# A change to a kernel

A Trainium2 kernel in raw Bass. Each change is traced through the code before it is run; then its result is given, and at the end why.

## The inputs

From the reference program:

~~~python
D_MODEL = 1024
BATCH = 1
SEQ = 128
DEPTH = 2
DEC_BATCH = 1
DEC_SEQ = 1024
PAST_LEN = 256
GRID_W = 64
N_EVEN = (DEPTH + 1) // 2
N_ODD = DEPTH // 2
MOD_CHUNKS = 6
EPS = 1e-6
CONV_DIM = D_MODEL // 2
CONV_W = 3
N_Q_HEADS = 8
N_KV_HEADS = 2
GQA_GROUP = N_Q_HEADS // N_KV_HEADS
HEAD_DIM = (D_MODEL // 2) // N_Q_HEADS
WINDOW = 128
ATTN_BLOCK = 128
ROPE_BASE = 10000.0
AB_IN = 3 * CONV_DIM + (N_Q_HEADS + 2 * N_KV_HEADS) * HEAD_DIM
AB_OUT = CONV_DIM + N_Q_HEADS * HEAD_DIM
GLA_HEADS = 4
GLA_DK = (D_MODEL // 2) // GLA_HEADS
GLA_DV = D_MODEL // GLA_HEADS
GLA_RANK = 16
GLA_GATE_NORM = 16.0
GLA_CHUNK = 64
GLA_IN = 2 * GLA_HEADS * GLA_DK + 2 * GLA_HEADS * GLA_DV + 2 * GLA_RANK
D_FF = 4 * D_MODEL
NEG_INF = -1e30
kernel_name = 'hybrid_diffusion_conv_swa_gla_step'
_drawn_inputs = setup_inputs
def setup_inputs(seed: int = 0) -> dict:
    key = jax.random.key(seed)
    ks = jax.random.split(key, 24)
    f32 = jnp.float32
    def nrm(k, shape, s):
        return jax.random.normal(k, shape, f32) * s
    return {
        'x_prompt': nrm(ks[0], (BATCH, SEQ, D_MODEL), 1.0),
        'x_sample': nrm(ks[1], (DEC_BATCH, DEC_SEQ, D_MODEL), 1.0),
        'cache_k': nrm(ks[2], (DEC_BATCH, N_EVEN, PAST_LEN, N_KV_HEADS, HEAD_DIM), 1.0),
        'cache_v': nrm(ks[3], (DEC_BATCH, N_EVEN, PAST_LEN, N_KV_HEADS, HEAD_DIM), 1.0),
        'state_fwd': nrm(ks[4], (DEC_BATCH, N_ODD, GLA_HEADS, GLA_DK, GLA_DV), 0.5),
        'state_bwd': nrm(ks[5], (DEC_BATCH, N_ODD, GLA_HEADS, GLA_DK, GLA_DV), 0.5),
        'c': nrm(ks[6], (DEC_BATCH, D_MODEL), 1.0),
        'c_ctx': nrm(ks[7], (D_MODEL,), 1.0),
        'mod_w': nrm(ks[8], (DEPTH, D_MODEL, MOD_CHUNKS * D_MODEL), D_MODEL ** -0.5),
        'mod_b': nrm(ks[9], (DEPTH, MOD_CHUNKS * D_MODEL), 0.02),
        'norm_g': 1.0 + nrm(ks[10], (DEPTH, 4, D_MODEL), 0.05),
        'ab_w_in': nrm(ks[11], (N_EVEN, D_MODEL, AB_IN), D_MODEL ** -0.5),
        'conv_w': nrm(ks[12], (N_EVEN, CONV_W, CONV_DIM), CONV_W ** -0.5),
        'attn_sink': nrm(ks[13], (N_EVEN, N_Q_HEADS), 1.0),
        'ab_w_out': nrm(ks[14], (N_EVEN, AB_OUT, D_MODEL), AB_OUT ** -0.5),
        'gla_w_in': nrm(ks[15], (N_ODD, D_MODEL, GLA_IN), D_MODEL ** -0.5),
        'gla_gate_w': nrm(ks[16], (N_ODD, 2, GLA_RANK, GLA_HEADS * GLA_DK), GLA_RANK ** -0.5),
        'gla_gate_b': nrm(ks[17], (N_ODD, 2, GLA_HEADS * GLA_DK), 0.1),
        'gla_norm_g': 1.0 + nrm(ks[18], (N_ODD, GLA_DV), 0.05),
        'gla_w_out': nrm(ks[19], (N_ODD, GLA_HEADS * GLA_DV, D_MODEL), (GLA_HEADS * GLA_DV) ** -0.5),
        'mlp_w1': nrm(ks[20], (DEPTH, D_MODEL, D_FF), D_MODEL ** -0.5),
        'mlp_w2': nrm(ks[21], (DEPTH, D_FF, D_MODEL), D_FF ** -0.5),
    }
def setup_inputs(seed=0):
    import zlib
    import numpy as np
    out = dict(_drawn_inputs(seed))
    spreads = {}
    factors = {'cache_k': 3.552,
     'cache_v': 3.131,
     'state_fwd': 25.86,
     'state_bwd': 29.274,
     'attn_sink': 8.0,
     'gla_norm_g': 8.595}
    for name, (base, spread) in spreads.items():
        noise = np.random.default_rng([zlib.crc32(name.encode()), seed]).standard_normal(out[name].shape)
        drawn = base * np.exp(spread * noise) if base else spread * noise
        out[name] = __import__('jax').numpy.asarray(drawn.astype(out[name].dtype))
    for name, factor in factors.items():
        out[name] = (out[name] * factor).astype(out[name].dtype)
    return out
~~~

## The kernel

This version passes the check below. Parts that the changes do not touch are left out, as marked.

~~~python
from contextlib import ExitStack, contextmanager
import numpy as np
import concourse.bass as bass
from concourse import mybir
ALU = mybir.AluOpType
ACT = mybir.ActivationFunctionType
F32 = mybir.dt.float32
F32R = mybir.dt.float32r
U8 = mybir.dt.uint8
AX_X = mybir.AxisListType.X
P = 128
D = 1024
DC = D // P
TILES = 9
TOK = TILES * P
GROUPS = 3
GT = TILES // GROUPS
GN = GT * P
LAT = TOK - P
EPS = 1e-6
KINDS = 6
CONV = D // 2
CC = CONV // P
HD = 64
# ... lines 25 to 29 left out
DV = 256
RANK = 16
ZR = 2 * RANK
GLA_IN = 3104
GATE_NORM = 16.0
LEVELS = [64, 32, 16, 8, 4, 2, 1]
# ... lines 36 to 41 stand in the diff
class Tally:
    def __init__(self, start=()):
        self.n = dict(start)
        self.i = None
        self.per = {}
    def last(self, sem, lag=0):
        v = self.n.get(sem.name, 0) - lag
        if self.i is not None and self.per.get(sem.name, 0):
            v = self.i * self.per[sem.name] + v
        return v
    def next(self, sem, n=1):
        self.n[sem.name] = self.n.get(sem.name, 0) + n
        return self.last(sem)
    add = next
# ... lines 56 to 58 left out
        before = dict(self.n)
# ... lines 60 to 67 left out
def build(nc, io):
    base = 16512
    Q = TILES * D * 4
    RA, RB, RC, RD = (base + i * Q for i in range(4))
    RW = base + 4 * Q
    PANEL = D * 4
    RS = RW + 3 * SLOTS * PANEL
# ... lines 75 to 84 stand in the diff
        return at(name, [P, TILES, chunks, P], dt, r)
    conv_f = at("conv_f", [P, CC, TOK], F32, RD)
    conv_lo = at("conv_lo", [P, CC, TOK], F32R, RD)
    conv_hi = at("conv_hi", [P, CC, TOK], F32R, RD + Q // 2)
    at_hi = [at(f"at_hi{g}", [P, CC, GN], F32R, RC + 8 * 4 * GN * g) for g in range(GROUPS)]
    at_lo = [at(f"at_lo{g}", [P, CC, GN], F32R, RC + 8 * 4 * GN * g + 16 * GN) for g in range(GROUPS)]
    q_t = at("q_t", [P, 4, TOK], F32, RB)
    k_t = at("k_t", [P, TOK], F32, RB + 18432)
# ... lines 93 to 111 left out
    v_n = at("v_n", [P, TILES, P], F32, RB + 23040)
# ... lines 113 to 124 left out
    HG = DC * GN * 4
# ... lines 126 to 131 left out
    h0 = [pair_of(f"h0{n}", [P] + hg, RA + HG * n, RC + HG * n) for n in range(GROUPS)]
# ... lines 133 to 141 left out
    p_lo = [at(f"p_lo{s}", [P, DC, P], F32R, RW + 2 * PANEL * order4[s]) for s in range(SLOTS)]
    p_hi = [at(f"p_hi{s}", [P, DC, P], F32R, RW + 2 * PANEL * order4[s] + PANEL) for s in range(SLOTS)]
# ... lines 144 to 173 left out
    vec2 = at("vec2", [P, P], F32, k + 1536)
    mods = at("mods", [P, 2, KINDS, DC, 2], F32, k + 2048)
    sink = at("sink", [P, 8], F32, k + 2880)
    eps = at("eps", [P, 1], F32, k + 2912)
    one1 = at("one1", [P, 1], F32, k + 2944)
    junk_n = at("junk_n", [P, D], mybir.dt.bfloat16, k + 3104)
    st_n = at("st_n", [P, 2, 4, 4, TILES], F32, k + 5152)
    assert k + 6592 <= nc.sbuf_usable_end
    rows1 = at("rows1", [P, P], F32, RS)
    rows2 = at("rows2", [P, P], F32, RS + 512)
# ... lines 184 to 186 left out
    with ExitStack() as ctx:
        ps = ctx.enter_context(nc.psum_tensor("ps", [P, 8, 512], F32))
        psf = ps[:, :, :].rearrange("p b n -> p (b n)")
# ... lines 190 to 196 stand in the diff
        cond_turned = sem("cond_turned")
        mod_turned = sem("mod_turned")
        mod_added = sem("mod_added")
        unit_done = [sem(f"unit_done{i}") for i in range(UNIT_BANKS)]
        unit_read = [sem(f"unit_read{i}") for i in range(UNIT_BANKS)]
# ... lines 202 to 204 left out
        v_turned = sem("v_turned")
# ... lines 206 to 208 left out
        first_in = [sem(f"first_in{i}") for i in range(GROUPS)]
        mod_rows = sem("mod_rows")
# ... lines 211 to 213 left out
        vec_turned = sem("vec_turned")
        vec_copied = sem("vec_copied")
        csil_ready = sem("csil_ready")
        mods_ready = sem("mods_ready")
# ... lines 218 to 221 left out
        pan_lo = sem("pan_lo")
# ... lines 223 to 231 left out
        pre_root = sem("pre_root")
        x_new = sem("x_new")
        xn_ready = sem("xn_ready")
        tr_done = sem("tr_done")
        tr_read = sem("tr_read")
        h_ready = sem("h_ready")
# ... lines 238 to 303 left out
        N_CONST = 6
        O_BANK, TURN_BANK, ROWS_BANK, ROPE_BANK, KC_BANK = 3, 3, 2, 7, 5
        ROUNDS = 2 * KINDS - 2
        LATE = ROUNDS * DC
        IN_PANELS = 2 + 4 + 3 * CC
# ... lines 309 to 316 stand in the diff
        MIXED = [(g, part) for g in range(GROUPS) for part in (1, 0)]
        MIX_CHUNKS = tuple(range(CC, DC)) + tuple(range(CC))
# ... lines 319 to 329 left out
        def pair_of_unit(u):
            return u - CONV_UNIT if u >= CONV_UNIT else None
# ... lines 332 to 335 left out
            return psf[:, (4 + 2 * u) * 512:(6 + 2 * u) * 512]
        def weights(p):
# ... lines 338 to 344 stand in the diff
            mod_unit += [CONV_UNIT + s] * ((2, 2, 0) if last else (0, 2, 2) if late_burst else (2, 1, 1))[s % 3]
        assert len(mod_unit) == LATE
# ... lines 347 to 358 stand in the diff
            half = r % 2
            return x[:, P + 512 * half:P + 512 * (half + 1)], slice(512 * half, 512 * (half + 1))
        def reads(u):
            return unit_read[u % UNIT_BANKS], u // UNIT_BANKS + 1
# ... lines 363 to 387 left out
        def act_makes_hi(g, c):
            return g > 0 and c % 3 == 2
# ... lines 390 to 392 left out
        def _(sp):
# ... lines 394 to 421 left out
            def in_panel(p):
                w_in = io["ab_w_in"][0]
                if p < 2:
                    feed([(0, P, 0, DC, columns(w_in[:, 4 * CONV:4 * CONV + 2 * P], p))], p % 3)
                elif p < 6:
                    qw = w_in[:, 3 * CONV:4 * CONV].rearrange("(k p) (u j n) -> u j p k n", p=P, u=2, n=HD)
                    feed([(0, P, HD * u, HD * (u + 1), qw[u, p - 2]) for u in range(2)], p % 3)
                else:
                    i, part = divmod(p - 6, 3)
                    part = (1, 2, 0)[part]
                    feed([(0, P, 0, DC, columns(w_in[:, part * CONV:(part + 1) * CONV], i))], p % 3)
            def late_mod(k):
                if k >= MODS:
                    sp.wait_ge(modp_used, FIRST_USED + k - MODS + 1)
                layer, kind = divmod(k // DC + 2, KINDS)
# ... lines 437 to 463 stand in the diff
                sp.dma_start(dst, src).then_inc(rope_in, 16)
            for dst, src in ((kc_n[:], io["cache_k"][0, 0].rearrange("(t p) h d -> p t (h d)", p=P)),
                             (v_c[:], io["cache_v"][0, 0].rearrange("(t p) h d -> p t (h d)", p=P)),
# ... lines 467 to 473 stand in the diff
                        late_mod(k + MODS)
            for p in range(3):
                feed(out_rows(0, out_chunk(0, p)))
            sp.wait_ge(modp_used, FIRST_USED + LATE)
            sp.sem_inc(pan_used, 1)
            feed(out_rows(0, out_chunk(0, 3)))
            def load_x(layer, n):
                if layer == 0:
                    if n == 0:
                        sp.dma_start(xt[0][:, 0, :], io["x_prompt"][0]).then_inc(x_loaded[0], 16)
                        sp.dma_start(xt[0][:, 1:3, :], io["x_sample"][0, 0:2 * P].rearrange("(t p) d -> p t d", p=P)).then_inc(
# ... lines 485 to 559 left out
                    out.append(("M", tile, level))
# ... lines 561 to 584 left out
            return e_ready, factor_at[("M" if kind == "g" else kind, tile, level)] + 1
# ... lines 586 to 661 left out
        def _(act):
# ... lines 663 to 671 left out
            def own(ins):
                ins.then_inc(act_own, 1)
                act.wait_ge(act_own, T.next(act_own))
# ... lines 675 to 679 left out
            def turn_take(bank, g, layer, kind, c, hi=None):
                act.wait_ge(tr_done, T.next(tr_done))
                n = turned[0]
                turned[0] += 1
                if n >= 2:
                    act.wait_ge(h_ready, n - 1)
                for out in ([h32[n % 2][:]] if hi is None else [h32[n % 2][:], hi]):
                    for lo, up, cond in conds(g):
                        last = nc.scalar.activation(out[:, lo * P:up * P], ps[:, bank, lo * P:up * P], ACT.Identity,
                                                    bias=mods[:, layer, kind, c, cond:cond + 1],
                                                    scale=mods[:, layer, kind + 1, c, cond:cond + 1])
                last.then_inc(tr_read, 1)
# ... lines 692 to 716 stand in the diff
                    nc.scalar.activation(dst, src, ACT.Copy, scale=1.0 if p < 2 else HD ** -0.5).then_inc(unit_read[b], 1)
                    return
                i, part = divmod(p - 6, 3)
                if part == 1:
                    if i:
                        act.wait_ge(conv_y, i)
                    else:
                        act.wait_ge(u_clear, 1)
                    if n == 0:
                        nc.scalar.activation(u_cv[:, 1:P + 1], ps[:, b, 0:P], ACT.Copy)
                        nc.scalar.activation(u_cv[:, P + 3:GN + 3], ps[:, b, P:GN], ACT.Copy).then_inc(unit_read[b], 1)
                    else:
                        nc.scalar.activation(u_cv[:, GN * n + 3:GN * (n + 1) + 3], src, ACT.Copy).then_inc(unit_read[b], 1)
                    return
                if part == 2:
                    act.wait_ge(conv_u, GROUPS * i + n + 1)
# ... lines 733 to 756 stand in the diff
                for u in range(2):
                    act.wait_ge(s_max, 2 * p + u + 1)
                    nc.scalar.activation(wide(out[u])[:, 0:n], s_bank(u)[:, 0:n], ACT.Exp, bias=x[:, 1, u:u + 1],
                                         accum_out=x[:, 2, u:u + 1])
                    head = p % 4 + 4 * u
                    nc.scalar.activation(x[:, 3, u:u + 1], sink[:, head:head + 1], ACT.Exp,
                                         bias=x[:, 1, u:u + 1]).then_inc(s_exp, 1)
# ... lines 764 to 769 left out
            def output_take(p):
                b, j = divmod(p, 4)
                act.wait_ge(pv_ready, p + 1)
                nc.scalar.activation(q_t[:, j, b * P:(b + 1) * P], ps[:, O_BANK, 2 * P:3 * P], ACT.Copy).then_inc(ao_taken, 1)
            def mixed_hi(i):
                g, part = MIXED[i]
                cols = slice(GN * g, GN * (g + 1))
                if part == 0:
                    act.wait_ge(conv_m, GROUPS * (CC - 1) + g + 1)
                    act.wait_ge(cache_out, 32)
                    nc.scalar.activation(conv_hi[:, :, cols], conv_f[:, :, cols], ACT.Copy).then_inc(mix_hi, 1)
                else:
                    if g:
                        act.wait_ge(ao_taken, PAIRS)
                    nc.scalar.activation(at_hi[g][:], q_t[:, :, cols], ACT.Copy).then_inc(mix_hi, 1)
            split = [0]
            def panel_hi(pieces=1, width=P):
                s = split[0] % SLOTS
                split[0] += 1
                panel_split_hi(s, pieces, width)
            for u in range(UNITS):
                p, n = divmod(u, GROUPS)
                pair = pair_of_unit(u)
                for q in rows_after(u):
                    late_rows(q)
                if pair is not None:
# ... lines 796 to 802 stand in the diff
                if u == UNITS - 3:
# ... lines 804 to 814 stand in the diff
                    nc.scalar.activation(kc_t[:], ps[:, KC_BANK, 0:2 * P], ACT.Copy)
                    nc.scalar.activation(k_out[:], ps[:, KC_BANK, 2 * P:3 * P], ACT.Copy).then_inc(kc_read, 1)
                    act.wait_ge(kc_read, 1)
                    act.dma_start(io["new_cache_k"][0, 0].rearrange("s h d -> s (h d)"), k_out[:]).then_inc(cache_out, 16)
                    act.dma_start(io["new_cache_v"][0, 0].rearrange("s h d -> s (h d)"), v_n[:, 0, :]).then_inc(cache_out, 16)
            output_take(PAIRS - 1)
            def post_square(layer, part, g, t):
                slot = OUT_SLOTS[g][t] if part == 0 else t
                act.wait_ge(acc_done[slot], T.next(acc_done[slot]))
                i = 3 * g + t
                own(nc.scalar.activation(junk_n[:], acc(slot), ACT.Square, scale=1.0 / 32, accum_out=st_n[:, layer, 2 * part, 0, i:i + 1]))
                nc.scalar.activation(st_n[:, layer, 2 * part, 1, i:i + 1], st_n[:, layer, 2 * part, 0, i:i + 1], ACT.Sqrt,
                                     bias=eps[:, 0:1]).then_inc(post_root, 1)
            def pre_square(layer, part, g):
                for t in range(GT):
# ... lines 830 to 834 left out
                    own(nc.scalar.activation(junk_n[:], xt[layer][:, i, :], ACT.Square, scale=1.0 / 32,
                                             accum_out=st_n[:, layer, 2 * part + 1, 0, i:i + 1]))
# ... lines 837 to 1088 left out
                    exp_factor("M", tile, level)
# ... lines 1090 to 1161 left out
        def _(dve):
            T = Tally()
            V = nc.vector
            def own(ins):
                ins.then_inc(dve_own, 1)
                dve.wait_ge(dve_own, T.next(dve_own))
            V.memset(ones[:], 1.0).then_inc(dve_set, 1)
            V.memset(eps[:], EPS).then_inc(dve_set, 1)
            V.memset(csil[:], 0.0).then_inc(dve_set, 1)
            dve.sem_inc(sq_ready, 2)
            T.add(sq_ready, 2)
            def split_lo(s, width=P):
# ... lines 1174 to 1186 stand in the diff
                turned[0] += 1
                dve.wait_ge(tr_read, T.next(tr_read))
# ... lines 1189 to 1196 stand in the diff
            dve.wait_ge(vec_copied, 2)
            for layer in range(2):
# ... lines 1199 to 1224 stand in the diff
                V.tensor_tensor(m, x, m, ALU.add).then_inc(mod_added, 1)
            def rope(r):
# ... lines 1227 to 1230 left out
                V.tensor_tensor(rt2[:], ps[:, ROPE_BANK, :], sinT[:, cols], ALU.mult).then_inc(rope_read, 1)
                own(V.tensor_tensor(x, x, cosT[:, cols], ALU.mult))
                dve.wait_ge(rope_read, r + 1)
                V.tensor_tensor(x, x, rt2[:], ALU.add).then_inc(rope_done, 1)
# ... lines 1235 to 1299 left out
            for u in range(UNITS):
# ... lines 1301 to 1304 left out
                if pair is not None:
                    maxima(pair)
                if pair is not None:
                    normalise(pair)
                if rope_after(u) is not None:
# ... lines 1310 to 1316 stand in the diff
                if u == UNITS - 2:
                    mixed_lo(0)
# ... lines 1319 to 1322 left out
            dve.wait_ge(mod_added, ROUNDS)
# ... lines 1324 to 1327 left out
            last.then_inc(mods_ready, 1)
            def post_add(layer, part, g, t):
                i = 3 * g + t
                r = st_n[:, layer, 2 * part, 2, i:i + 1]
                dve.wait_ge(post_root, T.next(post_root))
# ... lines 1333 to 1539 left out
                    scale("M", tile, level)
# ... lines 1541 to 1612 left out
        def _(pe):
            T = Tally()
            M = nc.tensor
            def turn(out, in_):
                n = in_.shape[0]
                return M.transpose(out, in_, ident[0:n, 0:n])
            pe.wait_ge(cond_in, 48)
            turn(ps[:, COND_BANK, 0:2 * DC], rows3[:]).then_inc(cond_turned, 1)
            rings = [0]
            def first_turn(g, c):
                b = TURN_RING[rings[0] % RING]
                if rings[0] >= RING:
                    pe.wait_ge(tr_read, rings[0] - RING + 1)
                rings[0] += 1
# ... lines 1627 to 1672 stand in the diff
                    last = turn(ps[:, TURN_BANK, i * P:(i + 1) * P], mod_r[:, i * P:(i + 1) * P])
                last.then_inc(mod_turned, 1)
                turns_late[0] = q + 1
            outputs, turns_late = [0], [0]
            def scores(p):
                b, j = divmod(p, 4)
                if p == 0:
                    for u in range(CONV_UNIT):
                        pe.wait_ge(*reads(u))
# ... lines 1682 to 1686 left out
                own = own_tiles(b)
# ... lines 1688 to 1690 left out
                for c0, first, m in runs:
                    for u in range(2):
                        rows = slice(HD * u, HD * (u + 1))
# ... lines 1694 to 1705 left out
            def output(p):
# ... lines 1707 to 1713 left out
                for i, (what, x) in enumerate(values):
                    for u in range(2):
                        cols = slice(HD * u, HD * (u + 1))
                        v = v_c[:, x, cols] if what == "ctx" else v_n[:, x, cols]
                        last = M.matmul(ps[cols, O_BANK, 2 * P:3 * P], v, weights(p)[1][u][:, i, :], start=(i == 0),
# ... lines 1719 to 1721 left out
            ahead = [(g, c) for g in range(GROUPS) for c in range(DC)]
            def turn_ahead():
# ... lines 1724 to 1758 stand in the diff
                for k in mods_after(u):
# ... lines 1760 to 1768 stand in the diff
                        last = turn(ps[:, ROPE_BANK, i * P:(i + 1) * P], v_t[:, (GT * n + i) * P:(GT * n + i + 1) * P])
                    last.then_inc(v_turned, 1)
                if u == 15:
                    pe.wait_ge(att_in, 64)
                    turn(ps[:, KC_BANK, 0:P], kc_n[:, 0, :])
                    turn(ps[:, KC_BANK, P:2 * P], kc_n[:, 1, :])
                    turn(ps[:, KC_BANK, 2 * P:3 * P], k_t[:, 0:P]).then_inc(kc_turned, 1)
                r = rope_after(u)
                if r is not None:
                    if r == 0:
                        pe.wait_ge(rope_in, 48)
                        pe.wait_ge(v_read, GROUPS)
                    else:
# ... lines 1782 to 1788 stand in the diff
                c = MIX_CHUNKS[c]
                if c < CC:
# ... lines 1791 to 1794 left out
            def next_panel():
                s = split[0] % SLOTS
                split[0] += 1
                pe.wait_ge(pan_lo, T.next(pan_lo))
# ... lines 1799 to 1833 left out
            def gate_chunk(bank, layer, kind, q):
                if bank in banks:
                    pe.wait_ge(banks[bank][0], banks[bank][1])
                for j in range(4):
                    c = 4 * (q % 2) + j
                    mm = turn(ps[:, bank, j * P:(j + 1) * P], mods[:, layer, kind, c, q // 2:q // 2 + 1].broadcast_to([P, P]))
# ... lines 1840 to 1842 left out
            def out_stage(layer, lhs):
                def bank_free(slot):
                    if layer == 0 and slot == 0 and acc_uses[slot] == 0:
                        pe.wait_ge(mod_added, ROUNDS)
# ... lines 1847 to 1850 left out
                for p in range(OP_PANELS):
# ... lines 1852 to 1859 left out
                        turn_o(TILES - 2 + p)
                    if layer and p == 4:
# ... lines 1862 to 1868 stand in the diff
                            banks[b] = (acc_read[GT], acc_uses[GT])
                    for k in turned_with(p):
                        turn_chunk(k % 2, k)
            def up(layer, g, i):
                b = i % 2
                s = next_panel()
                pe.wait_ge(up_read[b], T.next(up_read[b]))
# ... lines 1876 to 1878 left out
                for c in range(DC):
                    for w, x in ((p_hi, hi), (p_hi, lo), (p_lo, hi)):
                        mm = M.matmul(ps[:, b, 0:GN], w[s][:, c, :], x[:, c, :], start=(c == 0 and x is hi and w is p_hi),
# ... lines 1882 to 2037 left out
                    pe.wait_ge(xt_ready, factor_at[("M", tile, level)] + 1)
# ... lines 2039 to 2125 left out
def kernel(**inputs):
# ... lines 2127 to 2131 left out
    io = {name: nc.dram_tensor(name, a.shape, mybir.dt.from_np(a.dtype), kind="ExternalInput").ap()
          for name, a in arrays.items()}
    for name, shape in _OUTS:
        io[name] = nc.dram_tensor(name, shape, F32, kind="ExternalOutput").ap()
    for name in ("x_scratch", "og_scratch"):
        io[name] = nc.dram_tensor(name, (TILES, P, D), F32, kind="Internal").ap()
# ... lines 2138 to 2140 left out
~~~

## The check

Each version is built for the chip and then run in the instruction-level simulator with its race detector on. The run must end, and the outputs must be finite and agree with the reference within bounds. A version can fail by a data race, a semaphore race, a deadlock, NaN or inf, wrong values, a read of memory that it has not written, or a refusal by the build. The simulator fills memory that was never written with NaN and refuses most reads of bytes that still belong to an earlier tile.

## Change 1, to the kernel above

~~~diff
--- before.py
+++ after.py
@@ -36,6 +36,7 @@
 SLOTS = 4
 UNIT_BANKS = 2
 MODS = 5
+STEPS = 4
 MOD_ROWS = 32
 PARTS = 6
 BAND = 1e30
@@ -75,10 +76,16 @@
     RK = RS + 9248
     def at(name, shape, dt, offset):
         return nc.alloc_sbuf_tensor_at(name, shape, dt, offset=offset)
-    x_in = at("x_in", [P, TILES, D], F32, RB)
-    mod_w = [at(f"mod_w{i}", [P, 2 * D], F32, (RA, RC)[i // 4] + 8192 * (i % 4)) for i in range(DC)]
+    x_at = [RD + 3 * D * 4, RB + 28672, RB + 32768] + [RD + D * 4 * i for i in range(GT)] + [RB + 4608 + D * 4 * i for i in range(GT)]
+    x_in = [at(f"x_in{i}", [P, D], F32, o) for i, o in enumerate(x_at)]
+    x_pair = at("x_pair", [P, 2, D], F32, x_at[1])
+    x_group = [None] + [at(f"x_group{g}", [P, GT, D], F32, x_at[GT * g]) for g in range(1, GROUPS)]
+    MOD_HALF = DC // 2 * 512 * 4
+    mod_w = [[at(f"mod_w{s}{i}", [P, DC // 2, 2, 256], F32, o) for i, o in enumerate(x)]
+             for s, x in enumerate(((RA + 12288, RA + 12288 + MOD_HALF), (RC + 12288, RC + 12288 + MOD_HALF),
+                                    (RA + 28672, RC + 28672), (RA + 12288, RA + 12288 + MOD_HALF)))]
     mod_p = [at(f"mod_p{i}", [P, D], F32, RW + (6 + i) * PANEL) for i in range(MODS)]
-    mod_a = at("mod_a", [P, 512], F32, RW + 11 * PANEL)
+    mod_a = at("mod_a", [P, P], F32, RW + 11 * PANEL)
     mod_r = at("mod_r", [P, 256], F32, RW + 11 * PANEL + 2048)
     csil = at("csil", [P, DC, MOD_ROWS], F32, RW + 11 * PANEL + 3072)
     def acts(name, dt, r, chunks=DC):
@@ -190,7 +197,7 @@
         def sem(name):
             return ctx.enter_context(nc.semaphore(name))
         const_in = sem("const_in")
-        mod_landed = [sem(f"mod_landed{i}") for i in range(DC)]
+        mod_landed = [sem(f"mod_landed{i}") for i in range(STEPS)]
         modp_landed = [sem(f"modp_landed{i}") for i in range(MODS)]
         modp_used = sem("modp_used")
         cond_in = sem("cond_in")
@@ -309,8 +316,9 @@
         UNITS = IN_PANELS * GROUPS
         CONV_UNIT = 6 * GROUPS
         PAIRS = 4 * TILES
-        FIRST_USED = DC
-        TURN_RING = (5, 6, 7, 3)
+        FIRST_USED = STEPS
+        FIRST_UNITS = 3 * GROUPS
+        TURN_RING = (5, 6, 7)
         RING = len(TURN_RING)
         TURN_MODS, COND_BANK = 4, 4
         PIECES = 2 * GROUPS
@@ -338,7 +346,15 @@
             return (prob_0, prT_0) if p < 4 else (prob, prT)
         def wide(x):
             return x[:, :, :].rearrange("p t n -> p (t n)")
-        mod_unit = [u for u in range(2, CONV_UNIT) for _ in range(2)]
+        def unit_at(u):
+            return (u % 3, u // 3) if u < FIRST_UNITS else divmod(u, GROUPS)
+        def unit_of(p, n):
+            return 3 * n + p if p < 3 else GROUPS * p + n
+        def unit_bank(u):
+            return (0, 1, 3)[u % 3] if u < FIRST_UNITS else u % UNIT_BANKS
+        mod_unit = [u for u in range(2, 6) for _ in range(2)]
+        for u in range(FIRST_UNITS, CONV_UNIT):
+            mod_unit += [u] * (3 if u < 15 else 2)
         for s in range(UNITS - CONV_UNIT):
             late_burst = s // 3 % 3 == 2
             last = s >= UNITS - CONV_UNIT - 3
@@ -347,12 +363,9 @@
         def mods_after(u):
             return [k for k in range(LATE) if mod_unit[k] == u]
         def rows_after(u):
-            return [q for q in range(ROUNDS) if mod_unit[DC * q + DC - 1] + 1 == u]
+            return [q for q in range(ROUNDS) if max(mod_unit[DC * q + DC - 1] + 1, FIRST_UNITS) == u]
         def rope_after(u):
-            at_unit = {8: 0, 9: 1}
-            for j in range(4):
-                at_unit[10 + 3 * j] = 2 + 2 * j
-                at_unit[11 + 3 * j] = 3 + 2 * j
+            at_unit = {11 + r: r for r in range(10)}
             return at_unit.get(u)
         def rope_piece(r):
             x = k_t[:] if r < 2 else q_t[:, (r - 2) // 2, :]
@@ -437,27 +450,29 @@
                 b = k % DC
                 src = io["mod_w"][layer][P * b:P * (b + 1), kind * D:(kind + 1) * D]
                 sp.dma_start(mod_p[k % MODS][:], src).then_inc(modp_landed[k % MODS], 16)
-            def first_mod(b):
-                sp.dma_start(mod_w[b][:], io["mod_w"][0][P * b:P * (b + 1), 0:2 * D]).then_inc(mod_landed[b], 16)
+            def first_mod(s):
+                if s == STEPS - 1:
+                    sp.wait_ge(modp_used, 1)
+                for i in range(2):
+                    rows = slice(512 * i, 512 * (i + 1))
+                    for kind in range(2):
+                        src = io["mod_w"][0][rows, kind * D + 256 * s:kind * D + 256 * (s + 1)].rearrange("(b p) n -> p b n", p=P)
+                        sp.dma_start(mod_w[s][i][:, :, kind, :], src).then_inc(mod_landed[s], 16)
             def first_x(n):
                 if n == 0:
-                    sp.dma_start(x_in[:, 0, :], io["x_prompt"][0]).then_inc(first_in[0], 16)
-                    sp.dma_start(x_in[:, 1:3, :], io["x_sample"][0, 0:2 * P].rearrange("(t p) d -> p t d", p=P)).then_inc(
+                    sp.dma_start(x_in[0][:], io["x_prompt"][0]).then_inc(first_in[0], 16)
+                    sp.dma_start(x_pair[:], io["x_sample"][0, 0:2 * P].rearrange("(t p) d -> p t d", p=P)).then_inc(
                         first_in[0], 16)
                 else:
-                    sp.dma_start(x_in[:, 3 * n:3 * n + 3, :], io["x_sample"][0, GN * n - P:GN * (n + 1) - P].rearrange(
+                    sp.dma_start(x_group[n][:], io["x_sample"][0, GN * n - P:GN * (n + 1) - P].rearrange(
                         "(t p) d -> p t d", p=P)).then_inc(first_in[n], 16)
             first_x(0)
+            for s in range(STEPS):
+                first_mod(s)
+                if s < 3:
+                    in_panel(s)
             first_x(1)
-            for b in range(3):
-                first_mod(b)
             first_x(2)
-            for b in range(3, 6):
-                first_mod(b)
-            in_panel(0)
-            for b in range(6, DC):
-                first_mod(b)
-            in_panel(1)
             for k in range(MODS):
                 late_mod(k)
             for dst, src in ((cosT[:], io["c_cos"]), (sinT[:], io["c_sin"]), (rot[:], io["c_rot"])):
@@ -467,7 +482,9 @@
                              (band[:, 0, :], io["c_band"][:, 0, :]), (band[:, 2, :], io["c_band"][:, 1, :])):
                 sp.dma_start(dst, src).then_inc(att_in, 16)
             for u in range(UNITS):
-                if u % GROUPS == 0 and u // GROUPS + 2 < IN_PANELS:
+                if 6 <= u < 8:
+                    in_panel(u - 3)
+                if u >= FIRST_UNITS and u % GROUPS == 0 and u // GROUPS + 2 < IN_PANELS:
                     in_panel(u // GROUPS + 2)
                 for k in mods_after(u):
                     if k + MODS < LATE:
@@ -692,25 +709,28 @@
             def panel_split_hi(s, pieces=1, width=P):
                 act.wait_ge(pan_in[s], T.next(pan_in[s], 16 * pieces))
                 nc.scalar.activation(p_hi[s][:, :, 0:width], p_raw[s][:, :, 0:width], ACT.Copy).then_inc(pan_hi, 1)
-            def first_square(g):
-                for t in range(GT):
-                    i = GT * g + t
-                    if t == 0:
-                        act.wait_ge(first_in[g], 32 if g == 0 else 16)
-                    own(nc.scalar.activation(junk_n[:], x_in[:, i, :], ACT.Square, scale=1.0 / 32,
-                                             accum_out=st_n[:, 1, 3, 0, i:i + 1]))
-                    nc.scalar.activation(st_n[:, 1, 3, 1, i:i + 1], st_n[:, 1, 3, 0, i:i + 1], ACT.Sqrt,
-                                         bias=eps[:, 0:1]).then_inc(pre_root, 1)
+            def first_square(i):
+                if i % GT == 0:
+                    act.wait_ge(first_in[i // GT], 16 if i else 32)
+                own(nc.scalar.activation(junk_n[:], x_in[i][:], ACT.Square, scale=1.0 / 32,
+                                         accum_out=st_n[:, 1, 3, 0, i:i + 1]))
+                nc.scalar.activation(st_n[:, 1, 3, 1, i:i + 1], st_n[:, 1, 3, 0, i:i + 1], ACT.Sqrt,
+                                     bias=eps[:, 0:1]).then_inc(pre_root, 1)
+            def first_rows(s):
+                act.wait_ge(modp_used, s + 1)
+                if s:
+                    act.wait_ge(mod_turned, s)
+                nc.scalar.activation(mod_a[:], ps[:, ROWS_BANK, 0:P], ACT.Copy).then_inc(mod_rows, 1)
             def late_rows(q):
                 act.wait_ge(modp_used, FIRST_USED + DC * (q + 1))
                 if q:
-                    act.wait_ge(mod_turned, 1 + q)
+                    act.wait_ge(mod_turned, STEPS + q)
                 nc.scalar.activation(mod_r[:], ps[:, ROWS_BANK, 0:256], ACT.Copy).then_inc(mod_rows, 1)
             def unit_take(u):
-                p, n = divmod(u, GROUPS)
+                p, n = unit_at(u)
                 b = u % UNIT_BANKS
                 cols = slice(GN * n, GN * (n + 1))
-                src = ps[:, b, 0:GN]
+                src = ps[:, unit_bank(u), 0:GN]
                 act.wait_ge(unit_done[b], u // UNIT_BANKS + 1)
                 if p < 6:
                     dst = k_t[:, cols] if p == 0 else v_t[:, cols] if p == 1 else q_t[:, p - 2, cols]
@@ -733,24 +753,31 @@
                 elif i:
                     act.wait_ge(conv_m, GROUPS * (i - 1) + n + 1)
                 nc.scalar.activation(c_cv[:, cols], src, ACT.Copy).then_inc(unit_read[b], 1)
-            for g in range(GROUPS):
-                first_square(g)
-            panel_split_hi(0)
-            act.wait_ge(modp_used, DC)
-            nc.scalar.activation(mod_a[:], ps[:, ROWS_BANK, :], ACT.Copy).then_inc(mod_rows, 1)
-            act.wait_ge(mods_ready, 1)
             def first_take(g, c):
                 turn_take(TURN_RING[(DC * g + c) % RING], g, 0, 0, c, h0[g][0][:, c, :] if act_makes_hi(g, c) else None)
-            for c in range(DC):
-                first_take(0, c)
+            for i in range(GT):
+                first_square(i)
+            for s in range(STEPS):
+                if s < 3:
+                    panel_split_hi(s, pieces=2 if s == 2 else 1)
+                first_rows(s)
+                act.wait_ge(mods_ready, s + 1)
+                for c in (2 * s, 2 * s + 1):
+                    first_take(0, c)
+            for i in range(GT, 2 * GT):
+                first_square(i)
+            for u in range(3):
+                unit_take(u)
             for c in range(DC):
                 first_take(1, c)
-            panel_split_hi(1)
-            unit_take(0)
-            for c in range(DC):
+                if c in (1, 3, 5):
+                    first_square(2 * GT + c // 2)
+            for c in range(RING):
                 first_take(2, c)
-                if c == RING - 1:
-                    unit_take(1)
+            for u in range(3, 6):
+                unit_take(u)
+            for c in range(RING, DC):
+                first_take(2, c)
             def exps(p):
                 x = smx[:, p % 2]
                 out, n = weights(p)[0], pair_width(p)
@@ -796,7 +823,7 @@
                     exps(pair)
                 if pair:
                     output_take(pair - 1)
-                if u >= UNIT_BANKS:
+                if u >= 6:
                     unit_take(u)
                 if pair is not None:
                     turned_weights(pair)
@@ -804,11 +831,11 @@
                     mixed_hi(0)
                 if u >= UNITS - 2:
                     panel_hi(2)
-                if n == 0 and 0 < p < IN_PANELS - 1:
+                if u == 7 or n == 0 and 3 <= p < IN_PANELS - 1:
                     panel_split_hi((p + 1) % 3, pieces=2 if 2 <= p + 1 < 6 else 1)
-                if 6 <= u < 9:
-                    act.wait_ge(v_turned, u - 5)
-                    nc.scalar.activation(v_n[:, GT * (u - 6):GT * (u - 5), :],
+                if 9 <= u < 12:
+                    act.wait_ge(v_turned, u - 8)
+                    nc.scalar.activation(v_n[:, GT * (u - 9):GT * (u - 8), :],
                                          ps[:, ROPE_BANK, 0:GN].rearrange("p (t n) -> p t n", t=GT), ACT.Copy).then_inc(v_read, 1)
                 if u == 16:
                     act.wait_ge(kc_turned, 1)
@@ -1174,13 +1201,11 @@
                 dve.wait_ge(pan_hi, T.next(pan_hi))
                 V.tensor_tensor(p_lo[s][:, :, 0:width], p_raw[s][:, :, 0:width], p_hi[s][:, :, 0:width].bitcast(F32),
                                 ALU.subtract).then_inc(pan_lo, 1)
-            def first_scale(g):
-                for t in range(GT):
-                    i = GT * g + t
-                    r = st_n[:, 1, 3, 2, i:i + 1]
-                    dve.wait_ge(pre_root, T.next(pre_root))
-                    own(V.reciprocal(r, st_n[:, 1, 3, 1, i:i + 1]))
-                    V.tensor_scalar(x_in[:, i, :], x_in[:, i, :], r, None, ALU.mult).then_inc(xn_ready, 1)
+            def first_scale(i):
+                r = st_n[:, 1, 3, 2, i:i + 1]
+                dve.wait_ge(pre_root, T.next(pre_root))
+                own(V.reciprocal(r, st_n[:, 1, 3, 1, i:i + 1]))
+                V.tensor_scalar(x_in[i][:], x_in[i][:], r, None, ALU.mult).then_inc(xn_ready, 1)
             turned = [0]
             def turn_split(h, c, hi_made=False):
                 n = turned[0]
@@ -1189,8 +1214,17 @@
                 if not hi_made:
                     own(V.tensor_scalar(h[0][:, c, :], h32[n % 2][:], 1.0, None, ALU.mult))
                 V.tensor_tensor(h[1][:, c, :], h32[n % 2][:], h[0][:, c, :].bitcast(F32), ALU.subtract).then_inc(h_ready, 1)
-            first_scale(0)
-            first_scale(1)
+            def weigh(layer, kind, norm, plus, c0=0, c1=DC):
+                g = vec2[:, 32 * layer + 8 * norm + c0:32 * layer + 8 * norm + c1].unsqueeze(2).broadcast_to([P, c1 - c0, 2])
+                m = mods[:, layer, kind, c0:c1]
+                return V.scalar_tensor_tensor(out=m, in0=m, scalar=plus, in1=g, op0=ALU.add, op1=ALU.mult)
+            def first_add(s):
+                dve.wait_ge(mod_turned, s + 1)
+                m = mods[:, 0, 0:2, 2 * s:2 * s + 2]
+                own(V.tensor_tensor(m, ps[:, TURN_MODS, 0:P].rearrange("p (a i r) -> p a i r", a=2, i=2)[:, :, :, 0:2], m, ALU.add))
+                weigh(0, 1, 0, 1.0, 2 * s, 2 * s + 2).then_inc(mods_ready, 1)
+            for i in range(GT):
+                first_scale(i)
             dve.wait_ge(vec_turned, 1)
             V.tensor_copy(vec1[:, 0:96], ps[:, 7, 0:96]).then_inc(vec_copied, 1)
             V.tensor_copy(vec2[:, 0:86], ps[:, 7, P:P + 86]).then_inc(vec_copied, 1)
@@ -1199,26 +1233,25 @@
                 bias = vec1[:, 48 * layer:48 * (layer + 1)].rearrange("p (a c) -> p a c", c=DC).unsqueeze(3)
                 last = V.tensor_copy(mods[:, layer], bias.broadcast_to([P, KINDS, DC, 2]))
             own(last)
-            first_scale(2)
-            split_lo(0)
-            m0 = mods[:, 0, 0:2].rearrange("p a (j i) k -> p (a j) i k", i=4)
-            dve.wait_ge(mod_turned, 1)
-            own(V.tensor_tensor(m0, ps[:, TURN_MODS, :].rearrange("p (i j r) -> p j i r", i=4, j=4)[:, :, :, 0:2], m0, ALU.add))
-            def weigh(layer, kind, norm, plus):
-                g = vec2[:, 32 * layer + 8 * norm:32 * layer + 8 * (norm + 1)].unsqueeze(2).broadcast_to([P, DC, 2])
-                return V.scalar_tensor_tensor(out=mods[:, layer, kind], in0=mods[:, layer, kind], scalar=plus, in1=g,
-                                              op0=ALU.add, op1=ALU.mult)
-            weigh(0, 1, 0, 1.0).then_inc(mods_ready, 1)
-            for g in range(GROUPS):
-                for c in range(DC):
-                    turn_split(h0[g], c, act_makes_hi(g, c))
-                if g == 1:
-                    split_lo(1)
+            for s in range(STEPS):
+                if s < 3:
+                    split_lo(s)
+                first_add(s)
+                for c in (2 * s, 2 * s + 1):
+                    turn_split(h0[0], c, act_makes_hi(0, c))
+            for i in range(GT, 2 * GT):
+                first_scale(i)
+            for c in range(DC):
+                turn_split(h0[1], c, act_makes_hi(1, c))
+                if c in (1, 3, 5):
+                    first_scale(2 * GT + c // 2)
+            for c in range(DC):
+                turn_split(h0[2], c, act_makes_hi(2, c))
             dve.wait_ge(h_ready, GROUPS * DC)
             V.memset(u_cv[:], 0.0).then_inc(u_clear, 1)
             dve.wait_ge(u_clear, 1)
             def late_add(q):
-                dve.wait_ge(mod_turned, q + 2)
+                dve.wait_ge(mod_turned, STEPS + q + 1)
                 x = ps[:, TURN_BANK, 0:256].rearrange("p (i j r) -> p j i r", i=2, j=4)[:, :, :, 0:2]
                 layer, kind = divmod(q + 2, KINDS)
                 m = mods[:, layer, kind].rearrange("p (j i) k -> p j i k", i=2)
@@ -1310,7 +1343,7 @@
                     rope(rope_after(u))
                 if u > CONV_UNIT:
                     conv(u - 1)
-                if n == 1 and 0 < p < IN_PANELS - 1:
+                if n == 1 and 2 <= p < IN_PANELS - 1:
                     split_lo((p + 1) % 3)
                 for q in rows_after(u):
                     late_add(q)
@@ -1627,46 +1660,84 @@
                 if c == 0:
                     pe.wait_ge(xn_ready, T.next(xn_ready, GT))
                 for t in range(GT):
-                    last = turn(ps[:, b, t * P:(t + 1) * P], x_in[:, GT * g + t, c * P:(c + 1) * P])
+                    last = turn(ps[:, b, t * P:(t + 1) * P], x_in[GT * g + t][:, c * P:(c + 1) * P])
                 last.then_inc(tr_done, 1)
             late = [0]
             def used_before(mm):
                 if late[0]:
                     mm.then_inc(pan_used, late[0])
                     late[0] = 0
+            def unit_chunk(u, c):
+                p, n = unit_at(u)
+                s = p % 3
+                for w, x in ((p_hi, 0), (p_hi, 1), (p_lo, 0)):
+                    mm = M.matmul(ps[:, unit_bank(u), 0:GN], w[s][:, c, :], h0[n][x][:, c, :],
+                                  start=(c == 0 and x == 0 and w is p_hi), stop=(c == DC - 1 and w is p_lo))
+                    if c == 0 and x == 0 and w is p_hi and (n == 0 or u < FIRST_UNITS):
+                        used_before(mm)
+                if c == DC - 1:
+                    mm.then_inc(unit_done[u % UNIT_BANKS], 1)
+                    if n == 2:
+                        late[0] += 1
             def unit(u, between=None):
-                p, n = divmod(u, GROUPS)
-                b, s = u % UNIT_BANKS, p % 3
+                p, n = unit_at(u)
                 if n == 0:
                     pe.wait_ge(pan_lo, T.next(pan_lo))
-                if u >= UNIT_BANKS:
-                    pe.wait_ge(*reads(u - UNIT_BANKS))
+                pe.wait_ge(*reads(u - (3 if u < FIRST_UNITS else UNIT_BANKS)))
                 for c in range(DC):
-                    if p == 0:
+                    if u == 6:
                         pe.wait_ge(h_ready, DC * n + c + 1)
-                    for w, x in ((p_hi, 0), (p_hi, 1), (p_lo, 0)):
-                        mm = M.matmul(ps[:, b, 0:GN], w[s][:, c, :], h0[n][x][:, c, :],
-                                      start=(c == 0 and x == 0 and w is p_hi), stop=(c == DC - 1 and w is p_lo))
-                        if c == 0 and x == 0 and w is p_hi and n == 0:
-                            used_before(mm)
+                    unit_chunk(u, c)
                     if between is not None:
                         between(c)
-                mm.then_inc(unit_done[b], 1)
-                if n == 2:
-                    late[0] += 1
+            def first_mod(s):
+                pe.wait_ge(mod_landed[s], 64)
+                for b in range(DC):
+                    for j in range(4):
+                        last = M.matmul(ps[32 * j:32 * j + MOD_ROWS, ROWS_BANK, 0:P], csil[:, b, :],
+                                        mod_w[s][b // 4][:, b % 4, j // 2, P * (j % 2):P * (j % 2 + 1)], start=(b == 0),
+                                        stop=(b == DC - 1))
+                last.then_inc(modp_used, 1)
+            def first_mod_turn(s):
+                pe.wait_ge(mod_rows, s + 1)
+                if s:
+                    pe.wait_ge(mods_ready, s)
+                turn(ps[:, TURN_MODS, 0:P], mod_a[:]).then_inc(mod_turned, 1)
+            def chunks_of(panel, s):
+                first = (0, 1, 2)[panel]
+                if s < first:
+                    return ()
+                return range(0 if s == first else 2 * s, 2 * s + 2)
+            def first_units(s):
+                for u in range(3):
+                    if s == u:
+                        pe.wait_ge(pan_lo, T.next(pan_lo))
+                    for c in chunks_of(u, s):
+                        pe.wait_ge(h_ready, c + 1)
+                        unit_chunk(u, c)
+            def second_units():
+                for c in range(DC):
+                    pe.wait_ge(h_ready, DC + c + 1)
+                    for u in range(3, 6):
+                        if c == 0:
+                            pe.wait_ge(*reads(u - 3))
+                        unit_chunk(u, c)
+                    turn_ahead()
             def late_mod(k):
                 q, b = divmod(k, DC)
                 if b == 0 and q:
-                    pe.wait_ge(mod_rows, q + 1)
+                    pe.wait_ge(mod_rows, STEPS + q)
                 pe.wait_ge(modp_landed[k % MODS], 16 * (k // MODS + 1))
                 for j in range(4):
                     last = M.matmul(ps[32 * j:32 * j + MOD_ROWS, ROWS_BANK, 0:256], csil[:, b, :],
                                     mod_p[k % MODS][:, 256 * j:256 * (j + 1)], start=(b == 0), stop=(b == DC - 1))
                 last.then_inc(modp_used, 1)
             def late_turn(q):
-                pe.wait_ge(mod_rows, q + 2)
+                pe.wait_ge(mod_rows, STEPS + q + 1)
                 if q:
                     pe.wait_ge(mod_added, q)
+                else:
+                    pe.wait_ge(*reads(FIRST_UNITS - 1))
                 if outputs[0]:
                     pe.wait_ge(ao_taken, outputs[0])
                 for i in range(2):
@@ -1724,35 +1795,33 @@
                 if ahead:
                     first_turn(*ahead.pop(0))
             pe.wait_ge(csil_ready, 1)
-            for b in range(DC):
-                if b == 3:
-                    pe.wait_ge(const_in, 16 * N_CONST)
-                    turn(ps[:, 7, 0:96], rows1[0:96, :])
-                    turn(ps[:, 7, P:P + 86], rows2[0:86, :]).then_inc(vec_turned, 1)
-                if b == 6:
-                    pe.wait_ge(vec_copied, 2)
-                    for c in range(RING):
-                        turn_ahead()
-                pe.wait_ge(mod_landed[b], 16)
-                for j in range(4):
-                    last = M.matmul(ps[32 * j:32 * j + MOD_ROWS, ROWS_BANK, :], csil[:, b, :],
-                                    mod_w[b][:, 512 * j:512 * (j + 1)], start=(b == 0), stop=(b == DC - 1))
-                last.then_inc(modp_used, 1)
-            pe.wait_ge(mod_rows, 1)
-            for i in range(4):
-                last = turn(ps[:, TURN_MODS, i * P:(i + 1) * P], mod_a[:, i * P:(i + 1) * P])
-            last.then_inc(mod_turned, 1)
-            for u in range(GROUPS):
-                unit(u, lambda c: turn_ahead())
+            pe.wait_ge(const_in, 16 * N_CONST)
+            turn(ps[:, 7, 0:96], rows1[0:96, :])
+            turn(ps[:, 7, P:P + 86], rows2[0:86, :]).then_inc(vec_turned, 1)
+            pe.wait_ge(vec_copied, 2)
+            for c in range(RING):
+                turn_ahead()
+            first_mod(0)
+            first_mod_turn(0)
+            for s in range(STEPS):
+                if s + 1 < STEPS:
+                    first_mod(s + 1)
+                first_units(s)
+                for c in range(2 if s < 2 else 1 if s == 2 else RING):
+                    turn_ahead()
+                if s + 1 < STEPS:
+                    first_mod_turn(s + 1)
             for u in range(UNITS):
                 pair = pair_of_unit(u)
                 if pair is not None:
                     scores(pair)
                 if pair:
                     unit(u, lambda c: output(pair - 1) if c == 3 else None)
-                elif u >= GROUPS:
-                    unit(u)
-                if u == 2:
+                elif u == 3:
+                    second_units()
+                elif u >= 6:
+                    unit(u, (lambda c: turn_ahead()) if u == 6 else None)
+                if u == 6:
                     pe.wait_ge(tr_read, T.next(tr_read, GROUPS * DC))
                 if pair is not None:
                     turn_weights(pair)
@@ -1760,9 +1829,9 @@
                     late_mod(k)
                 for q in rows_after(u):
                     late_turn(q)
-                if 5 <= u < 8:
-                    n = u - 5
-                    pe.wait_ge(*reads(GROUPS + n))
+                if 8 <= u < 11:
+                    n = u - 8
+                    pe.wait_ge(*reads(unit_of(1, n)))
                     if n:
                         pe.wait_ge(v_read, n)
                     for i in range(GT):
@@ -1782,7 +1851,7 @@
                         pe.wait_ge(rope_read, r)
                     p = 0 if r < 2 else 2 + (r - 2) // 2
                     for n in range(GROUPS):
-                        pe.wait_ge(*reads(GROUPS * p + n))
+                        pe.wait_ge(*reads(unit_of(p, n)))
                     M.matmul(ps[:, ROPE_BANK, :], rot[:], rope_piece(r)[0], start=True, stop=True).then_inc(rope_mm, 1)
             output(PAIRS - 1)
             def mixed(x, tile, c):
@@ -1862,7 +1931,7 @@
                         pe.wait_ge(gm_lo, TILES)
                     if 4 * layer <= p < 4 * layer + 4:
                         if layer == 0 and p == 0:
-                            pe.wait_ge(mods_ready, 2)
+                            pe.wait_ge(mods_ready, STEPS + 1)
                         gate_chunk(p % 2, layer, 2, p - 4 * layer)
                     if p == DC:
                         for b in range(2):
~~~

### Trace

1. Hunks in order.
- `STEPS = 4`; `x_in` becomes nine tiles in RD and RB; `mod_w` becomes four steps of two halves in RA and RC; `mod_a` shrinks to [P, P].
- `mod_landed` has four semaphores; `FIRST_USED = 4`; `TURN_RING = (5, 6, 7)`.
- `unit_at`, `unit_of`, `unit_bank` reorder units 0 to 8 over banks 0, 1, 3; `mod_unit`, `rows_after`, `rope_after` move.
- SP: stepped `first_mod`, new load order, panels 3 and 4 issued at u = 6, 7.
- ACT, DVE, PE: start rewritten in four steps; v, rope and split positions moved; gate wait becomes `STEPS + 1`.

2. Layout in bytes. Q = 36864. `h0[n]` takes RA + 12288n and RC + 12288n. `mod_w[0]` and `mod_w[3]` cover RA+12288..28672, `mod_w[1]` RC+12288..28672, `mod_w[2]` RA and RC +28672..36864. All alias `h0[1]` or `h0[2]`, none `h0[0]`. The first write of `h0[1]` follows `tr_read` 9, after the take of (1,0). On ACT that take stands after `first_rows(3)`, which waits `modp_used` 4. Closed.
`mod_w[3]` overwrites `mod_w[0]` after `sp.wait_ge(modp_used, 1)`, the completion of `first_mod(0)`.

3. `x_in` against RB and RD. Tiles 0, 3, 4, 5 lie in RD+0..16384; tiles 1, 2 at RB+28672..36864, above `v_n` (ends 27648); tiles 6 to 8 at RB+4608..16896, inside `q_t[:, 1:4]`. Units 2, 5, 8 write `q_t[:, 0]` (RB+0..4608), which ends exactly where tile 6 starts. `q_t[:, 1]` is first written by `unit_take(9)`, after all 24 takes on ACT, each of which waited `tr_done`. Declarations at lines 93 to 111 are left out.

4. `mod_unit` count: 8 entries for u = 2..5, 18 for u = 9..14, 6 for u = 15..17, total 32, equal to the old 16 × 2. Round 0 ends at unit 5, so `rows_after` gives 9; round 1 ends at 11, giving 12.

5. First mod steps. Four DMAs give `mod_landed[s]` 64. Quadrant j holds kind j // 2, chunk 2s + j % 2; after the turn the columns are 32j + r, which `(a i r)` with a = 2, i = 2 reads as kind, chunk, condition. Each quadrant has its own `start` at b = 0; the Trainium skill, "PSUM — Partial Sum Buffer", states groups in different quadrants of one bank are independent.
Bank 2: PE issues `first_mod(s + 1)` after `first_mod_turn(s)`, which waited `mod_rows` s + 1. Bank 4: `first_mod_turn(s)` waits `mods_ready` s. `mod_a` is rewritten after `mod_turned` s. `late_mod(0)` at u = 2 follows `first_mod_turn(3)` and its wait for `mod_rows` 4. Late counts shift from 1 to 4 consistently: `mod_rows` STEPS + q + 1, `mod_turned` STEPS + q + 1.

6. Ring and deadlock, group 0. Turns 0 to 2 come up front. Step 0: `first_units(0)` needs `h_ready` 2, given by takes 0, 1 after `mods_ready` 1. Turns 3, 4 need `tr_read` 1, 2. Step 1: turns 5, 6 need `tr_read` 3, 4, available after `mods_ready` 2. Step 2: `chunks_of(2, 2)` is 0..5; turn 7 needs `tr_read` 5. Step 3: turns 8, 9, 10 need `tr_read` 6, 7, 8 and `xn_ready` 6; ACT runs squares 3 to 5 right after take 7. Each wait has its producer earlier.
Bank 7: the first ring turns follow `vec_copied` 2.

7. Groups 1 and 2. `second_units` issues turns 11..18. Turn 16 comes at c = 5 and needs `xn_ready` 9. `first_square(8)` follows take (1,5), turn 13, already issued; `first_scale(8)` follows split (1,5). Turns 17, 18 need `tr_read` 15, 16. ACT takes 16, 17, 18, then `unit_take(3..5)`; unit 3 finishes at c = 7, before turn 18. Unit 6 waits `reads(3)`, then after chunk c issues turn 19 + c, needing `tr_read` 17 + c; chunk 3 needs `h_ready` 20, from turn 19. Turn 23 comes after chunk 4. Units 7, 8 need no `h_ready` wait, since unit 6 waited for 24. No cycle appears.

8. Shared `unit_done[u % 2]` and `unit_read`. Units finish on PE in order 0, 1, 2, 3, 4, 5, and takes run in order of u, so the count u // 2 + 1 names unit u. Unit 2 increments `unit_done[0]` to 2 without waiting for `unit_take(0)`. Does that let the wait for 1 be met by another increment? Both come from PE matmuls; the Trainium skill, "TensorE: Matmul & The Clock Gate", states matmuls end in program order, so the value 1 always comes from unit 0.

9. Unit banks at the switch. Units 6, 7, 8 use banks 0, 1, 3. Unit 9 uses 9 % 2 = 1 and waits `reads(7)`, bank 1's last user. Unit 10 uses bank 0 and waits `reads(8)`; `unit_take(8)` follows `unit_take(6)` on ACT, and the Trainium skill, "PSUM — Partial Sum Buffer", states the ScalarE queue is strict FIFO. Whether the detector accepts this chain is not printed; the order rests on that queue. Bank 3: `late_turn(0)` at u = 9 waits `reads(8)`.

10. Bank 7 for v turns at u = 8, 9, 10: PE passed `tr_read` 24 at u = 6. They need units 1, 4, 7, all read; ACT copies at u = 9..11. Rope r runs at u = 11 + r: r = 0 needs `v_read` 3 and units 0, 3, 6; r = 4 at 15 needs units 9..11; r = 8 at 19 needs 15..17. ACT's copy at 11 follows `unit_take(11)`, done by PE before rope 0. Pairs 0 to 3 are tile 0, columns 0..128, which rope does not touch; rope ends at 20, before pair 4 at 22.

11. Panels. ACT splits panels 0, 1, 2 in the steps, 3 at u = 7, none at u = 6 (p = 2), 4 at u = 9, 5 at 12. DVE splits 3 at u = 7, 4 at 10. `pan_used` gets its first increment from PE on unit 7's first matmul, after unit 6 frees panel 0, the second on unit 8, the third on unit 9. Slot 0 `p_hi` is rewritten after `pan_in`, behind `feed`. The body of `feed` is left out. SP order: at u = 2 `late_mod(5)` needs `modp_used` 5, reached by PE at u = 2; at u = 5 `late_mod(12)` needs 12, reached at PE's u = 5; then `in_panel(3)`, needed at unit 9. PE's `late_mod(0)` needs only loads issued earlier on SP. Panel 5 at SP's u = 9 precedes loads k = 13.., which PE needs from u = 10; it depends on unit 9's first matmul at most.

12. `mods_ready`: four step increments, then the fifth after `mod_added` ROUNDS, matching `STEPS + 1`. `late_add(0)` touches kind 2, disjoint from kinds 0, 1.

13. Weighing. No certain fault was found. The riskiest new accesses are the loads of `mod_w` under `h0[1]` and `h0[2]`, closed by `act.wait_ge(modp_used, s + 1)` ahead of those takes, and unit 10's write to bank 0, closed by `reads(8)` through ACT's order. Remaining risk is a race in left-out aliases or `feed`. The forecast is a pass.

Verdict before the run: it passes the check (chance of passing: 66 in 100).

### Result

The version read memory that it had not written, or went out of bounds.

~~~text
RuntimeError: Attempt to read data for sbuf tensor x_in1_50 (id: 7) accessed memory that's potentially conflicting with
  - x_pair_58 (line 78, 
~~~

## Trying a fix

The message refuses a read of `x_in1_50` (id 7) because its bytes conflict with `x_pair_58`; it is cut after line 78, the `alloc_sbuf_tensor_at` call in `at`. The change declares nine tensors in `x_in`, then `x_pair` at `x_at[1]` over tiles 1 and 2, and `x_group[1]`, `x_group[2]` over tiles 3 to 8. `first_x(0)` writes tile 1 only as `x_pair`. After `first_in[0]`, `first_square(1)` reads the same bytes as `x_in1`, which nothing has written. Address and wait are right; the owner is not. Setting it off: the new `x_in` list of separate tensors. Tiles 2 to 8 have the same slip. A repair can give each byte one tensor for load, scaling and reads. Making `x_in` entries views of the loaded tensors keeps every DMA and count; splitting the loads would change both.

~~~diff
--- before.py
+++ after.py
@@ -78,7 +78,9 @@
         return nc.alloc_sbuf_tensor_at(name, shape, dt, offset=offset)
     x_at = [RD + 3 * D * 4, RB + 28672, RB + 32768] + [RD + D * 4 * i for i in range(GT)] + [RB + 4608 + D * 4 * i for i in range(GT)]
-    x_in = [at(f"x_in{i}", [P, D], F32, o) for i, o in enumerate(x_at)]
+    x_in = [at("x_in0", [P, D], F32, x_at[0])]
     x_pair = at("x_pair", [P, 2, D], F32, x_at[1])
     x_group = [None] + [at(f"x_group{g}", [P, GT, D], F32, x_at[GT * g]) for g in range(1, GROUPS)]
+    x_in += [x_pair[:, t, :] for t in range(2)]
+    x_in += [x_group[g][:, t, :] for g in range(1, GROUPS) for t in range(GT)]
     MOD_HALF = DC // 2 * 512 * 4
     mod_w = [[at(f"mod_w{s}{i}", [P, DC // 2, 2, 256], F32, o) for i, o in enumerate(x)]
~~~

Each load now writes the tensor that `first_square`, `first_scale` and `first_turn` read, at unchanged addresses, with unchanged semaphore counts, so the refusal should end for all nine tiles. Slicing a view again, as in `x_in[i][:]`, should work as it does for `psf`. The first run stopped early, so a later fault may be hidden: a race in a left-out alias of RB or RD, the shared `unit_done` counts, or the switch of unit banks. A pass is somewhat more likely than not. Chance of passing: 66 in 100.

The patched version passed the check.

The run confirms that using one tensor for the load, the scaling and the reads of each tile ends the refusal; the patched version was not run on a chip. The patch only quiets the check: addresses, DMAs, waits and order are as before, and nothing is given up. Tile 0 never had the slip, since it was loaded and read as `x_in[0]`; the patch mends the other eight. The `x_group` views were not tested apart from the `x_pair` views.

## Why change 1 failed

The rule comes from the simulator: most reads through one tensor of bytes that belong to another are refused, even at the right address. Before the change, a single `x_in` tensor served both load and read. By the code, only the checker objects: the byte ranges match, and `act.wait_ge(first_in[i // GT], 16 if i else 32)` covers both DMAs of group 0.

The trace in hindsight. Step 1 recorded only "`x_in` becomes nine tiles in RD and RB" and omitted `x_pair` and `x_group`. Step 3 checked byte ranges against `q_t` and `v_n` but never asked which name writes each tile. The printed `first_x` shows it: of the nine, only `x_in[0]` is a DMA destination. Step 13 therefore ranked the wrong accesses as riskiest.

Step 9 is wrong that the reuse of bank 0 rests on ACT's queue, and step 13 repeats it. Unit 10 waits `reads(8)`, which is `unit_read[0]` at 5; the takes of units 0, 2, 4, 6 and 8 make up that count, so the take of unit 6 is counted directly. That code is unchanged in the patched version, which passed.

To carry over. When a change lets two separately allocated SBUF tensors cover the same bytes, find for each read the last write of those bytes, and see that it goes through the same tensor or a view of it. Matching addresses do not satisfy the simulator's ownership check.
